# A change to a kernel

A Trainium2 kernel in Tile for eight cores. Each change is traced through the code before it is run; then its result is given, and at the end why.

## The inputs

From the reference program:

~~~python
D_MODEL = 2048
BATCH = 1
SEQ = 128
DEPTH = 2
DEC_BATCH = 1
DEC_SEQ = 128
PAST_LEN = 128
GRID_W = 64
A_WIDTH = 1024
A_HEADS = 8
A_DK = A_WIDTH // A_HEADS
A_DV = A_WIDTH // A_HEADS
B_WIDTH = 1024
B_GROUPS = 4
B_CHUNK = 128
C_GROUPS = 4
SCAN_CHUNK = 64
D_FF = 5632
CONV_W = 3
N_HGRN_LAYERS = (DEPTH + 1) // 2
IN_WIDTH_0 = 5 * A_WIDTH + 2 * B_WIDTH
IN_SPLITS = (A_WIDTH, 2 * A_WIDTH, 3 * A_WIDTH, 4 * A_WIDTH, 5 * A_WIDTH, 5 * A_WIDTH + B_WIDTH)
EPS = 1e-6
kernel_name = 'hybrid_hgrn2_gmlp_fnet_convffn_diffusion_step'
_first_inputs = setup_float32
_narrow_inputs = setup_float32
~~~

The reference program's inputs, by name, type and shape, before any split over the cores:

~~~text
x_prompt: bfloat16 [1, 128, 2048]
x_sample: bfloat16 [1, 128, 2048]
state_l0_hgrn: bfloat16 [1, 2, 8, 128, 128]
c: bfloat16 [1, 2048]
c_ctx: bfloat16 [2048]
mod_w_0: bfloat16 [2048, 12288]
mod_b_0: bfloat16 [12288]
norm1_0: bfloat16 [2048]
w_in_0: bfloat16 [2048, 7168]
hgrn_lb: bfloat16 [2, 2, 1024]
hgrn_gnorm_0: bfloat16 [128]
gmlp_vnorm_0: bfloat16 [1024]
gmlp_ws_0: bfloat16 [4, 128, 128]
gmlp_bs_0: bfloat16 [4, 128]
w_out_0: bfloat16 [2048, 2048]
norm2_0: bfloat16 [2048]
ffn_up_0: bfloat16 [2048, 11264]
ffn_conv_w_0: bfloat16 [3, 11264]
ffn_conv_b_0: bfloat16 [11264]
ffn_down_0: bfloat16 [5632, 2048]
mod_w_1: bfloat16 [2048, 12288]
mod_b_1: bfloat16 [12288]
norm1_1: bfloat16 [2048]
w_out_1: bfloat16 [2048, 2048]
norm2_1: bfloat16 [2048]
ffn_up_1: bfloat16 [2048, 11264]
ffn_conv_w_1: bfloat16 [3, 11264]
ffn_conv_b_1: bfloat16 [11264]
ffn_down_1: bfloat16 [5632, 2048]
final_norm: bfloat16 [2048]
~~~

## The kernel

This version passes the check below.

~~~python
import numpy as np
import ml_dtypes
from concourse import mybir
import concourse.bass as bass
BF = mybir.dt.bfloat16
F = mybir.dt.float32
U16 = mybir.dt.uint16
AF = mybir.ActivationFunctionType
ALU = mybir.AluOpType
EPS = 1e-6
GROUPS = [list(range(8))]
def input_shard_spec():
    return {}
def _tables():
    f = np.arange(512, dtype=np.float64)
    ang = 2 * np.pi * np.outer(f, f) / 512.0
    cc, ss = np.cos(ang) / 16.0, np.sin(ang) / 16.0
    dd = np.stack([np.concatenate([cc[:, h * 256:(h + 1) * 256], ss[:, h * 256:(h + 1) * 256]], axis=1) for h in range(2)])
    n = np.arange(128, dtype=np.float64)
    an = 2 * np.pi * np.outer(n, n) / 128.0
    sq = np.concatenate([np.cos(an) / 16.0, -np.sin(an) / 16.0], axis=1)
    j = np.arange(128)[:, None] % 64
    i = np.arange(64)[None, :]
    mf = (j <= i).astype(np.float32)
    mb = (j >= i).astype(np.float32)
    pm = np.zeros((8, 8), np.float32)
    for r in range(8):
        pm[r, (r // 2) * 2:(r // 2) * 2 + 2] = 1.0
    b = ml_dtypes.bfloat16
    return dd.astype(b), np.concatenate([sq, np.eye(128), mf, mb], axis=1).astype(b), pm
def kernel(tc, ins, outs):
    nc = tc.nc
    v, s, g, pe, sp = nc.vector, nc.scalar, nc.gpsimd, nc.tensor, nc.sync
    dft_np, const_np, pm_np = _tables()
    dft_d = nc.inline_tensor(dft_np, "dft_tab")
    const_d = nc.inline_tensor(const_np, "const_tab")
    pm_d = nc.inline_tensor(pm_np, "pair_tab")
    W2 = 4
    pid = sp.partition_id()
    vpid = v.partition_id()
    spid = s.partition_id()
    NG = 4
    from contextlib import ExitStack
    with ExitStack() as st:
        cp = st.enter_context(tc.sbuf_pool(name="cp", bufs=1))
        wp = st.enter_context(tc.sbuf_pool(name="wp", bufs=10))
        k1 = st.enter_context(tc.sbuf_pool(name="k1", bufs=1))
        kr = st.enter_context(tc.sbuf_pool(name="kr", bufs=2))
        pa = st.enter_context(tc.psum_pool(name="pa", bufs=4))
        pb = st.enter_context(tc.psum_pool(name="pb", bufs=4))
        sa = st.enter_context(ExitStack())
        ka = sa.enter_context(tc.sbuf_pool(name="ka", bufs=1))
        kp = sa.enter_context(tc.sbuf_pool(name="kpa", bufs=2))
        hist, wp2, wcnt = [], [], [0]
        def throttle(ins, n):
            hist.append((ins, n))
            room, j = 1200000, len(hist) - 1
            while j >= 0 and room >= hist[j][1]:
                room -= hist[j][1]
                j -= 1
            if j >= 0:
                tc.add_manual_dep(ins.ins, hist[j][0].ins.name, mybir.DependencyInfo(mybir.DependencyClass.Sync, mybir.DependencyReason.DATA), reason="dma depth")
        def wtile():
            wcnt[0] += 1
            if wcnt[0] > 20 and (wcnt[0] - 21) % 14 < 4:
                return wp2[0].tile([128, 4096], BF, name="v", tag="v")
            return wp.tile([128, 4096], BF, name="w", tag="w")
        def psA():
            return pa.tile([128, 512], F, name="acc", tag="acc")
        def psS():
            return pb.tile([128, 512], F, name="sm", tag="sm")
        def psT():
            return pb.tile([128, 1024], BF, name="smt", tag="sm")
        def bc_mid(ap, n):
            return ap.unsqueeze(1).to_broadcast([ap.shape[0], n, ap.shape[1]])
        ones = cp.tile([128, 1], BF, name="ones")
        v.memset(ones[:], 1.0)
        onesb = cp.tile([128, 128], BF, name="onesb")
        v.memset(onesb[:], 1.0)
        onesf = cp.tile([128, 128], F, name="onesf")
        v.memset(onesf[:], 1.0)
        mhalf = cp.tile([128, 1], F, name="mhalf")
        v.memset(mhalf[:], -0.5)
        identf = cp.tile([128, 128], F, name="identf")
        rst = cp.tile([128, 4, 33], F, name="rst")
        v.memset(rst[:], 0.0)
        v.memset(rst[:, :, 0:1], 1.0)
        fx = [ka.tile([128, 2, 4, 33], F, name=f"fx{t}") for t in range(2)]
        for t in range(2):
            v.memset(fx[t][:, 0, :, 32:33], 0.0)
            v.memset(fx[t][:, 1, :, 0:1], 0.0)
        rowsE = cp.tile([128, 128], BF, name="rowsE")
        rowsA = cp.tile([128, 128], BF, name="rowsA")
        rowsB = cp.tile([128, 128], BF, name="rowsB")
        g.memset(rowsE[:], 0.0)
        g.memset(rowsA[:], 0.0)
        g.memset(rowsB[:], 0.0)
        sct = [cp.tile([128, 2, 64], BF, name=f"sct{t}") for t in range(2)]
        vz = [cp.tile([128, 2, 128], BF, name=f"vz{t}") for t in range(2)]
        msg = [ka.tile([128, 8, 128], BF, name=f"msg{t}") for t in range(2)]
        for t in range(2):
            g.memset(msg[t][:], 0.0)
            g.memset(sct[t][:], 0.0)
            g.memset(vz[t][:], 0.0)
        wd5 = cp.tile([128, 2048], BF, name="wd5")
        g.memset(wd5[64:128, :], 0.0)
        act_ = [cp.tile([128, 6, 128], BF, name=f"act{t}") for t in range(2)]
        for t in range(2):
            g.memset(act_[t][64:128, 5, :], 0.0)
        small = []
        def load(out, in_):
            throttle(sp.dma_start(out=out, in_=in_), 2 * int(np.prod(out.shape)))
            if small:
                o, i = small.pop(0)
                sp.dma_start(out=o, in_=i)
        craw = cp.tile([128, 2, 16], BF, name="craw")
        sp.dma_start(out=craw[:, 0, :], in_=ins["c_ctx"][:].rearrange("(p k) -> p k", k=16))
        sp.dma_start(out=craw[:, 1, :], in_=ins["c"][0, :].rearrange("(p k) -> p k", k=16))
        xin = [ins["x_prompt"][0], ins["x_sample"][0]]
        xo = [cp.tile([128, 256], BF, name=f"xo{t}") for t in range(2)]
        for t in range(2):
            sp.dma_start(out=xo[t][:], in_=xin[t][:, bass.ds(pid * 256, 256)])
        consts = cp.tile([128, 512], BF, name="consts")
        sp.dma_start(out=consts[:], in_=const_d[:, :])
        v.tensor_copy(identf[:], consts[:, 256:384])
        seqC, seqS = consts[:, 0:128], consts[:, 128:256]
        ident = consts[:, 256:384]
        modw = [ins["mod_w_0"], ins["mod_w_1"]]
        def load_mod(l, j):
            w = wtile()
            wv = w[:].rearrange("p (k c) -> p k c", c=256)
            src = modw[l][:, bass.ds(pid * 256 + j * 2048, 256)].rearrange("(p k) c -> p k c", k=16)
            for h in range(NG):
                n = 16 // NG
                load(wv[:, n * h:n * h + n, :], src[:, n * h:n * h + n, :])
            return wv
        wm_sc = load_mod(0, 1)
        sp.dma_start(out=rowsE[0:12, :], in_=ins["mod_b_0"][:].rearrange("(j c) -> j c", j=6)[:, bass.ds(pid * 256, 256)].rearrange("j (a c) -> j a c", a=2))
        sp.dma_start(out=rowsE[12:14, :], in_=ins["norm1_0"][bass.ds(pid * 256, 256)].rearrange("(a c) -> a c", a=2))
        wm_sh = load_mod(0, 0)
        def row(tile, r0, src, n):
            small.append((tile[r0:r0 + n, :], src))
        row(rowsA, 34, ins["hgrn_lb"][:, :, bass.ds(pid * 128, 128)], 4)
        row(rowsA, 38, ins["hgrn_gnorm_0"][:].unsqueeze(0), 1)
        row(rowsA, 39, ins["gmlp_vnorm_0"][bass.ds(pid * 128, 128)].unsqueeze(0), 1)
        wsr = cp.tile([128, 128], BF, name="wsr")
        small.append((wsr[:], ins["gmlp_ws_0"][bass.ds(pid // 2, 1), :, :].rearrange("a p q -> (a p) q")))
        bsB = cp.tile([128, 128], BF, name="bsB")
        small.append((bsB[:], ins["gmlp_bs_0"][bass.ds(pid // 2, 1), :].to_broadcast([128, 128])))
        pm = cp.tile([128, 8], F, name="pm")
        small.append((pm[:], pm_d[bass.ds(pid, 1), :].to_broadcast([128, 8])))
        st0 = cp.tile([128, 2, 128], BF, name="st0")
        small.append((st0[:], ins["state_l0_hgrn"][0, :, bass.ds(pid, 1), :, :].rearrange("d a k v -> k (d a) v")))
        for i, nm in enumerate(["norm2_0", "norm1_1", "norm2_1", "final_norm"]):
            row(rowsA, 26 + 2 * i, ins[nm][bass.ds(pid * 256, 256)].rearrange("(a c) -> a c", a=2), 2)
        row(rowsA, 12, ins["mod_b_1"][:].rearrange("(j c) -> j c", j=6)[:, bass.ds(pid * 256, 256)].rearrange("j (a c) -> j a c", a=2), 12)
        for l in range(2):
            cw, cb = ins[f"ffn_conv_w_{l}"], ins[f"ffn_conv_b_{l}"]
            b0 = 44 * l
            for h in range(2):
                o = 5632 * h
                row(rowsB, b0 + 15 * h, cw[:, bass.ds(pid * 704 + o, 640)].rearrange("t (i c) -> t i c", c=128), 15)
                row(rowsB, b0 + 33 + 5 * h, cb[bass.ds(pid * 704 + o, 640)].rearrange("(i c) -> i c", c=128), 5)
                small.append((rowsB[b0 + 30:b0 + 33, 64 * h:64 * h + 64], cw[:, bass.ds(pid * 704 + o + 640, 64)]))
                small.append((rowsB[b0 + 43:b0 + 44, 64 * h:64 * h + 64], cb[bass.ds(pid * 704 + o + 640, 64)].unsqueeze(0)))
        vdst = [k1.tile([128, 8, 1], F, name=f"vdst{t}") for t in range(2)]
        adst = [[k1.tile([128, 2080], BF, name=f"adst{t}{i}") for i in range(3)] for t in range(2)]
        stdst = k1.tile([128, 8, 256], BF, name="stdst")
        allo = [stdst[:]] + [x[:] for x in vdst + adst[0] + adst[1]]
        cc = st.enter_context(tc.collective(replica_groups=GROUPS, shared_outs=allo, sems=29))
        semi = [0]
        def slots(tile, n):
            return tile[:, 0:8 * n].rearrange("p (r f) -> p r f", f=n)
        def bcast(dst, src, repeat=None, rearrange=None):
            sem = cc.sems[semi[0]]
            semi[0] += 1
            inc = cc.remote_dma_broadcast_einops(dst, src, remote_sem=sem, repeat=repeat, rearrange=rearrange)
            cc.wait_inc(sem, inc, acquire=[dst])
        def rsqrt(out, in_, scale):
            v.tensor_scalar(out, in_, scale, EPS, op0=ALU.mult, op1=ALU.add)
            g.tensor_tensor(out, out, mhalf[:], op=ALU.pow)
        sc = cp.tile([128, 2, 16], BF, name="sc")
        s.activation(sc[:], craw[:], AF.Silu)
        def columns(rt, nm):
            p = psT()
            pe.transpose(p[:, 0:128], rt[:], ident)
            c = cp.tile([128, 128], F, name=nm)
            v.tensor_copy(c[:], p[:, 0:128])
            return c
        colE = columns(rowsE, "colE")
        modv = [cp.tile([128, 12, 2], F, name=f"modv{l}") for l in range(2)]
        svec = [[cp.tile([128, 2, 2], F, name=f"svec{l}{i}") for i in range(2)] for l in range(2)]
        pay = [[[cp.tile([128, 260], BF, name=f"pay{t}{l}{i}") for i in range(2)] for l in range(2)] for t in range(2)]
        def mod_mm(l, j, wv):
            p = psS()
            for ct in range(2):
                for k in range(16):
                    pe.matmul(p[:, 2 * ct:2 * ct + 2], wv[:, k, ct * 128:(ct + 1) * 128], sc[:, :, k], start=k == 0, stop=k == 15)
            mb = colE[:, 2 * j:2 * j + 2] if l == 0 else colA[:, 12 + 2 * j:14 + 2 * j]
            mv = modv[l][:, 2 * j:2 * j + 2, :]
            v.tensor_tensor(mv, p[:, 0:4].rearrange("p (a b) -> p a b", b=2), mb.unsqueeze(2).to_broadcast([128, 2, 2]), op=ALU.add)
            if j in (1, 4):
                i = j // 4
                nw = colE[:, 12:14] if l + i == 0 else colA[:, 24 + 4 * l + 2 * i:26 + 4 * l + 2 * i]
                v.scalar_tensor_tensor(svec[l][i][:], mv, 1.0, nw.unsqueeze(2).to_broadcast([128, 2, 2]), op0=ALU.add, op1=ALU.mult)
            if j in (0, 3):
                for t in range(2):
                    v.tensor_copy(pay[t][l][j // 3][:, 0:258].rearrange("p (a b) -> p a b", b=129)[:, :, 128], mv[:, :, t])
        mod_mm(0, 1, wm_sc)
        mod_mm(0, 0, wm_sh)
        def residual(l, j, t, p, x, xn=None, cts=(0, 1)):
            if xn is None:
                xn = kr.tile([128, 2, 128], F, name="xr", tag=f"xr{t}", bufs=2)
            for ct in cts:
                v.scalar_tensor_tensor(xn[:, ct, :], p[:, ct * 128:(ct + 1) * 128], modv[l][:, 2 * j + ct, t:t + 1], x[:, ct, :], op0=ALU.mult, op1=ALU.add)
            return xn
        def squares(x, sqx=None, cts=(0, 1)):
            if sqx is None:
                sqx = kr.tile([128, 2, 128], BF, name="sqx", tag="sqx", bufs=3)
            s.activation(sqx[:, cts[0]:cts[-1] + 1, :], x[:, cts[0]:cts[-1] + 1, :], AF.Square)
            return sqx
        def send_ss(sqx, out):
            pss = psS()
            for ct in range(2):
                pe.matmul(pss[:, 0:1], sqx[:, ct, :], ones[:], start=ct == 0, stop=ct == 1)
            v.tensor_copy(out[:, 0:1], pss[:, 0:1])
            v.tensor_tensor(out[:, 1:2], pss[:, 0:1], out[:, 0:1], op=ALU.subtract)
        def payload(l, i, t, x, sqx=None, cts=(0, 1)):
            pl = pay[t][l][i]
            sqx = squares(x, sqx, cts)
            for ct in cts:
                v.tensor_scalar(pl[:, ct * 129:ct * 129 + 128], x[:, ct, :], svec[l][i][:, ct, t:t + 1], None, op0=ALU.mult)
            return sqx
        def send(l, i, t, sqx, dst):
            pl = pay[t][l][i]
            send_ss(sqx, pl[:, 258:260])
            bcast(slots(dst, 260), pl[:], repeat="R p f -> S p R f")
        def row_scale(dst, n):
            rq = kr.tile([128, 1], F, name="rq", tag="rq")
            v.reduce_sum(rq[:], slots(dst, n)[:, :, n - 2:n], axis=mybir.AxisListType.XY)
            rsqrt(rq[:], rq[:], 1.0 / 2048)
            return rq
        def hx_tile(dst, k, n=129):
            return slots(dst, 260)[:, k // 2, (k % 2) * 129:(k % 2) * 129 + n]
        def scales(dst):
            rq = row_scale(dst, 260)
            dg = kr.tile([128, 128], F, name="dg", tag="dg")
            v.tensor_scalar(dg[:], identf[:], rq[:], None, op0=ALU.mult)
            pr = psS()
            pe.matmul(pr[:, 0:128], onesf[:], dg[:], start=True, stop=True)
            rb = kr.tile([128, 128], F, name="rb", tag="rb")
            s.copy(rb[:], pr[:, 0:128])
            return rb
        x0T = []
        for t in range(2):
            p = psT()
            for k in range(2):
                pe.transpose(p[:, k * 128:(k + 1) * 128], xo[t][:, k * 128:(k + 1) * 128], ident)
            x0 = cp.tile([128, 2, 128], F, name=f"x0T{t}")
            v.tensor_copy(x0[:].rearrange("p a b -> p (a b)"), p[:, 0:256])
            x0T.append(x0)
        for t in range(2):
            send(0, 0, t, payload(0, 0, t, x0T[t]), adst[t][1])
        def load_wo(l):
            w = wtile()
            wv = w[:].rearrange("p (k c) -> p k c", c=256)
            src = ins[f"w_out_{l}"][:, bass.ds(pid * 256, 256)].rearrange("(k p) c -> p k c", p=128)
            for h in range(NG):
                n = 16 // NG
                load(wv[:, n * h:n * h + n, :], src[:, n * h:n * h + n, :])
            return wv
        def load_up(l):
            up = ins[f"ffn_up_{l}"]
            wA = []
            for h in range(2):
                w = wtile()
                wv = w[:].rearrange("p (k c) -> p k c", c=256)
                src = up[:, bass.ds(pid * 704 + 5632 * h, 256)].rearrange("(k p) c -> p k c", p=128)
                for q_ in range(NG):
                    n = 16 // NG
                    load(wv[:, n * q_:n * q_ + n, :], src[:, n * q_:n * q_ + n, :])
                wA.append(wv)
            wB = []
            for q_ in range(4):
                w = wtile()
                wv = w[:, 0:3584].rearrange("p (k h c) -> p k h c", h=2, c=448)
                for h in range(2):
                    src = up[:, bass.ds(pid * 704 + 5632 * h + 256, 448)].rearrange("(k p) c -> p k c", p=128)
                    for z in range(2):
                        load(wv[:, 2 * z:2 * z + 2, h, :], src[:, 4 * q_ + 2 * z:4 * q_ + 2 * z + 2, :])
                wB.append(wv)
            return wA, wB
        win = ins["w_in_0"]
        wblk = []
        for o, n in ((0, 2), (2, 2)):
            w = wtile()
            wv = w[:].rearrange("p (k c) -> p k c", c=256)
            src = win[:, bass.ds(pid * 896 + o * 128, 256)].rearrange("(k p) c -> p k c", p=128)
            for h in range(NG):
                m = 16 // NG
                load(wv[:, m * h:m * h + m, :], src[:, m * h:m * h + m, :])
            for i in range(2):
                wblk.append([wv[:, k, i * 128:(i + 1) * 128] for k in range(16)])
        wc = []
        src = win[:, bass.ds(pid * 896 + 512, 384)].rearrange("(k p) c -> p k c", p=128)
        for q_ in range(2):
            w = wtile()
            wv = w[:, 0:3072].rearrange("p (k c) -> p k c", c=384)
            for h in range(2):
                load(wv[:, 4 * h:4 * h + 4, :], src[:, 8 * q_ + 4 * h:8 * q_ + 4 * h + 4, :])
            wc.append(wv)
        for i in range(3):
            wblk.append([wc[k // 8][:, k % 8, i * 128:(i + 1) * 128] for k in range(16)])
        rcv = [slots(adst[t][2], 128) for t in range(2)]
        mixw = [load_mod(0, j) for j in (2, 4, 3)] + [load_wo(0)]
        wts0 = load_up(0)
        E_ = mybir.EngineType
        st.enter_context(tc.manual_schedule(engines={E_.PE, E_.DVE, E_.Activation, E_.Pool}))
        rbs = [None, None]
        def evac(t, grp, p):
            rb = rbs[t]
            n = len(grp)
            pv = p[:, 0:129 * n].rearrange("p (i c) -> p i c", c=129)
            wsh = kp.tile([128, 3], F, name="wsh", tag="wsh")
            v.tensor_copy(wsh[:, 0:n], pv[:, :, 128])
            pu = kp.tile([128, 3, 128], F, name="pu", tag="pu")
            v.tensor_tensor(pu[:, 0:n, :], pv[:, :, 0:128], bc_mid(rb[:], n), op=ALU.mult)
            for j, i in enumerate(grp):
                if j == 0 or (t == 0 and j == 1 and n == 3):
                    v.tensor_scalar(msg[t][:, bass.ds((vpid * 7 + i) % 8, 1), :], pu[:, j:j + 1, :], wsh[:, j:j + 1], None, op0=ALU.add)
                else:
                    s.activation(msg[t][:, bass.ds((spid * 7 + i) % 8, 1), :], pu[:, j:j + 1, :], AF.Identity, bias=wsh[:, j:j + 1])
        def small_vectors():
            colA = columns(rowsA, "colA")
            p = psT()
            pe.transpose(p[:, 0:128], wsr[:], ident)
            wsT = cp.tile([128, 128], BF, name="wsT")
            v.tensor_copy(wsT[:], p[:, 0:128])
            lb4 = colA[:, 34:38].rearrange("p (d l) -> p d l", l=2)
            lbd = cp.tile([128, 2], F, name="lbd")
            v.tensor_tensor(lbd[:].unsqueeze(2), lb4[:, :, 0:1], lb4[:, :, 1:2], op=ALU.subtract)
            s.activation(lbd[:], lbd[:], AF.Tanh, scale=0.5)
            lb = [cp.tile([128, 2], F, name=f"lb{i}") for i in range(3)]
            v.tensor_scalar(lb[0][:], lbd[:], -0.25, 0.25, op0=ALU.mult, op1=ALU.add)
            v.tensor_scalar(lb[1][:], lbd[:], 0.25, 0.75, op0=ALU.mult, op1=ALU.add)
            v.tensor_scalar(lb[2][:], lbd[:], 0.25, -0.25, op0=ALU.mult, op1=ALU.add)
            gn5 = cp.tile([128, 2], F, name="gn5")
            v.tensor_scalar(gn5[:, 0:1], colA[:, 38:39], float(128 ** -0.5), None, op0=ALU.mult)
            v.tensor_scalar(gn5[:, 1:2], colA[:, 39:40], 0.5, None, op0=ALU.mult)
            return colA, wsT, lb, gn5
        for gi, grp in enumerate(((0, 1), (2, 3), (4, 5, 6))):
            pt_ = [psA(), psA()]
            for ch in range(4):
                for t in range(2):
                    for j, i in enumerate(grp):
                        for k in range(4 * ch, 4 * ch + 4):
                            pe.matmul(pt_[t][:, j * 129:(j + 1) * 129], wblk[i][k], hx_tile(adst[t][1], k), start=k == 0 and j == 0, stop=k == 15 and j == len(grp) - 1)
                if gi == 0 and ch >= 2:
                    rbs[ch - 2] = scales(adst[ch - 2][1])
            if gi == 1:
                colA, wsT, (lbo, lbt, lbn), gn5 = small_vectors()
            for t in range(2):
                evac(t, grp, pt_[t])
                if gi == 2:
                    bcast(rcv[t], msg[t][:].rearrange("p s c -> p (s c)"), rearrange="R p (S c) -> S p R c")
        def typ(t, b, pr):
            return rcv[t][:, bass.ds((pr + (b + 1)) // 8 + b, 1), :]
        def sub(tile, off, dims):
            a = tile[:]
            return bass.AP(tensor=a.tensor, offset=a.offset + off, ap=[list(a.ap[0])] + dims)
        def cut_(tile, off, ds, cs):
            return sub(tile, off, [[ds, 2], [cs, 2], [1, 32]])
        first = (0, 1)
        abt, fsb_ = [None, None], [None]
        def gla(t):
            FX = fx[t]
            E = kp.tile([128, 2, 128], F, name="E", tag="E")
            for i, b in enumerate((1, 2)):
                s.activation(E[:, i:i + 1, :], typ(t, b, spid), AF.Tanh, scale=0.5)
            iv = kp.tile([128, 2, 128], BF, name="iv", tag="iv")
            for i, b in enumerate((3, 6)):
                v.tensor_copy(iv[:, i:i + 1, :], typ(t, b, vpid))
            psc = psA()
            v.memset(psc[:, 0:128], 0.0)
            pv = psT()
            for i in range(2):
                pe.transpose(pv[:, i * 128:(i + 1) * 128], iv[:, i, :], ident)
            KK = kp.tile([128, 2, 128], F, name="KK", tag="KK")
            for d in range(2):
                v.tensor_scalar(sub(FX, d * 66, [[33, 2], [133, 2], [1, 32]]), E[:, d, :].rearrange("p (c h t) -> p c h t", h=2, c=2), lbo[:, d:d + 1], lbt[:, d:d + 1], op0=ALU.mult, op1=ALU.add)
            xg = kp.tile([128, 2, 128], F, name="xg", tag="xg")
            s.copy(xg[:, 0, :], pv[:, 128:256])
            s.copy(xg[:, 1:2, :], typ(t, 5, spid))
            x2 = kp.tile([128, 2, 128], F, name="x2", tag="x2")
            s.activation(x2[:], xg[:], AF.Square)
            s.activation(x2[:], x2[:], AF.Identity, scale=0.044715, bias=onesf[:, 0:1])
            g.tensor_tensor(x2[:], x2[:], xg[:], op=ALU.mult)
            for d in range(2):
                s.activation(KK[:, d, :], E[:, d, :], AF.Identity, scale=lbn[:, d:d + 1], bias=lbo[:, d:d + 1])
            q = kp.tile([128, 128], F, name="q", tag="q")
            s.activation(q[:].unsqueeze(1), typ(t, 0, spid), AF.Silu)
            s.activation(x2[:], x2[:], AF.Tanh, scale=0.7978845608028654)
            yield
            H = kp.tile([128, 2, 4, 33], F, name="H", tag="H")
            rs_ = rst[:].rearrange("p a b -> p (a b)")
            v.tensor_tensor_scan(sub(H, 132, [[1, 132]]), sub(FX, 132, [[1, 132]]), rs_, 0.0, op0=ALU.mult, op1=ALU.add)
            v.tensor_tensor_scan(sub(H, 131, [[-1, 132]]), sub(FX, 131, [[-1, 132]]), rs_, 0.0, op0=ALU.mult, op1=ALU.add)
            R = kp.tile([128, 2, 4, 33], F, name="R", tag="R")
            v.tensor_scalar(R[:], H[:], 1e-37, None, op0=ALU.max)
            K = kp.tile([128, 2, 128], BF, name="K", tag="K")
            Q = kp.tile([128, 2, 128], BF, name="Q", tag="Q")
            yield
            v.reciprocal(cut_(R, 133, -67, 33), cut_(R, 133, -67, 33))
            v.tensor_tensor(cut_(K, 0, 160, 64), cut_(H, 1, 197, 33), cut_(KK, 0, 160, 64), op=ALU.mult)
            v.tensor_tensor(cut_(K, 32, 96, 64), cut_(R, 133, -67, 33), cut_(KK, 32, 96, 64), op=ALU.mult)
            pk = psT()
            for d in range(2):
                pe.transpose(pk[:, d * 128:(d + 1) * 128], K[:, d, :], ident)
            gl = kp.tile([128, 2, 128], F, name="gl", tag="gl")
            v.scalar_tensor_tensor(gl[:], x2[:], 1.0, xg[:], op0=ALU.add, op1=ALU.mult)
            V = vz[t]
            for c in range(2):
                s.copy(V[64 * c:64 * c + 64, c, :], pv[64 * c:64 * c + 64, 0:128])
            KT = kp.tile([128, 2, 128], BF, name="KT", tag="KT")
            s.copy(KT[:].rearrange("p a b -> p (a b)"), pk[:, 0:256])
            vss = kp.tile([128, 1], F, name="vss", tag="vss")
            vj = kp.tile([128, 128], F, name="vj", tag="vj")
            s.activation(vj[:], gl[:, 0, :], AF.Square, accum_out=vss[:])
            bcast(vdst[t][:], vss[:], repeat="R p f -> S p R f")
            yield
            v.tensor_tensor(cut_(Q, 32, 96, 64), cut_(H, 133, -67, 33), cut_(q, 32, -32, 64), op=ALU.mult)
            v.reciprocal(cut_(R, 1, 197, 33), cut_(R, 1, 197, 33))
            v.tensor_tensor(cut_(Q, 0, 160, 64), cut_(R, 1, 197, 33), cut_(q, 0, 32, 64), op=ALU.mult)
            SC1 = kp.tile([128, 2, 2], F, name="SC1", tag="SC1")
            v.tensor_tensor(SC1[:].rearrange("p a b -> p (a b)"), H[:, 0, :, 0], H[:, 1, :, 32], op=ALU.mult)
            b2 = kp.tile([128, 2, 2], F, name="b2", tag="b2")
            v.tensor_tensor(b2[:, 0, :], sub(H, 164, [[-65, 2]]), sub(H, 33, [[197, 2]]), op=ALU.mult)
            def dec(i, d, c):
                if i == 1:
                    return SC1[:, d, c:c + 1]
                return H[:, 0, 2 * d + c, 0:1] if (i == 0) == (d == 0) else H[:, 1, 2 * d + c, 32:33]
            sq1 = kp.tile([128, 2, 128], BF, name="sq1", tag="sq1")
            sq0 = kp.tile([128, 2, 128], BF, name="sq0", tag="sq0")
            sx = kp.tile([128, 2, 128], BF, name="sx", tag="sx")
            if t == 1:
                v.tensor_tensor(b2[:, 1, :], sub(SC1, 0, [[3, 2]]), sub(H, 33, [[197, 2]]), op=ALU.mult)
                for d in range(2):
                    v.tensor_scalar(sq0[:, d, :], st0[:, d, :], dec(0, d, first[d]), None, op0=ALU.mult)
                    v.tensor_scalar(sx[:, d, :], st0[:, d, :], b2[:, 1, d:d + 1], None, op0=ALU.mult)
            yield
            pkv = psA()
            kvr = pkv[:].rearrange("p (d c x) -> p d c x", d=2, c=2)
            for d in range(2):
                if t == 1:
                    pe.matmul(kvr[:, d, first[d], :], KT[:, d, :], V[:, first[d], :], start=True, stop=True)
                else:
                    pe.matmul(kvr[:, d, :, :], KT[:, d, :], V[:], start=True, stop=True)
            for d in range(2):
                for c in range(2):
                    for hf in range(2):
                        j0 = 64 * c + 32 * hf
                        full = hf == d
                        i0 = 0 if full else 32 * hf
                        n = 64 if full else 32
                        pe.matmul(psc[j0:j0 + 32, 64 * d + i0:64 * d + i0 + n], K[:, d, j0:j0 + 32], Q[:, d, 64 * c + i0:64 * c + i0 + n], start=True, stop=True, tile_position=(0, j0))
            for d in range(2):
                if t == 0:
                    v.tensor_scalar(sq1[:, d, :], kvr[:, d, first[d], :], b2[:, 0, d:d + 1], None, op0=ALU.mult)
                else:
                    v.scalar_tensor_tensor(sq1[:, d, :], kvr[:, d, first[d], :], b2[:, 0, d:d + 1], sx[:, d, :], op0=ALU.mult, op1=ALU.add)
            v.copy_predicated(sct[t][:].rearrange("p d i -> p (d i)"), consts[:, 384:512].bitcast(U16), psc[:, 0:128])
            sg = kp.tile([128, 128], F, name="sg", tag="sg")
            s.activation(sg[:].unsqueeze(1), typ(t, 4, spid), AF.Silu)
            yield
            po = psA()
            for c in range(2):
                r_ = slice(64 * c, 64 * c + 64)
                mm = [(V[:, c, :], sct[t][:, d, :]) for d in range(2)]
                for d in range(2):
                    if c != first[d]:
                        mm.append((sq1[:, d, :], Q[:, d, r_]))
                    elif t == 1:
                        mm.append((sq0[:, d, :], Q[:, d, r_]))
                for n_, (lw, rw) in enumerate(mm):
                    pe.matmul(po[:, r_], lw, rw, start=n_ == 0, stop=n_ == len(mm) - 1)
            sqo = kp.tile([128, 128], BF, name="sqo", tag="sqo")
            s.activation(sqo[:], po[:, 0:128], AF.Square)
            prs = psS()
            pe.matmul(prs[:, 0:1], sqo[:], ones[:], start=True, stop=True)
            to = kp.tile([128, 128], F, name="to", tag="to")
            v.scalar_tensor_tensor(to[:], po[:, 0:128], gn5[:, 0:1], sg[:], op0=ALU.mult, op1=ALU.mult)
            yield
            vs2 = kp.tile([128, 1], F, name="vs2", tag="vs2")
            v8 = kp.tile([128, 8], F, name="v8", tag="v8")
            v.scalar_tensor_tensor(v8[:], vdst[t][:].rearrange("p a b -> p (a b)"), 1.0, pm[:], op0=ALU.mult, op1=ALU.mult, accum_out=vs2[:])
            rsqrt(vs2[:], vs2[:], 1.0 / 1024)
            ro = kp.tile([128, 1], F, name="ro", tag="ro")
            v.tensor_scalar(ro[:], prs[:, 0:1], 1.0 / 128 / 128, EPS, op0=ALU.mult, op1=ALU.add)
            g.tensor_tensor(ro[:], ro[:], mhalf[:], op=ALU.pow)
            yield
            vn = kp.tile([128, 128], BF, name="vn", tag="vn")
            v.tensor_scalar(vn[:], gl[:, 0, :], vs2[:], None, op0=ALU.mult)
            pm_ = psS()
            pe.matmul(pm_[:, 0:128], vn[:], wsT[:], start=True, stop=True)
            do = kp.tile([128, 128], F, name="do", tag="do")
            v.tensor_scalar(do[:], identf[:], ro[:], None, op0=ALU.mult)
            rs = psS()
            pe.matmul(rs[:, 0:128], onesf[:], do[:], start=True, stop=True)
            yield
            ab = k1.tile([128, 2, 128], BF, name=f"ab{t}")
            mx = kp.tile([128, 128], F, name="mx", tag="mx")
            v.scalar_tensor_tensor(mx[:], pm_[:, 0:128], gn5[:, 1:2], bsB[:], op0=ALU.mult, op1=ALU.add)
            v.scalar_tensor_tensor(ab[:, 1, :], mx[:], 0.5, gl[:, 1, :], op0=ALU.mult, op1=ALU.mult)
            v.tensor_tensor(ab[:, 0, :], to[:], rs[:, 0:128], op=ALU.mult)
            bcast(slots(adst[t][0], 256), ab[:].rearrange("p a b -> p (a b)"), repeat="R p f -> S p R f")
            if t == 0:
                yield
                fs = kp.tile([128, 2, 128], F, name="fs", tag="fs", bufs=1)
                fsb = k1.tile([128, 2, 128], BF, name="fsb")
                sd = kp.tile([128, 2], F, name="sd", tag="sd")
                for d in range(2):
                    c0, c1 = first[d], 1 - first[d]
                    v.tensor_tensor(sd[:, d:d + 1], dec(2, d, c0), dec(1, d, c1), op=ALU.mult)
                    v.tensor_scalar(fs[:, d, :], kvr[:, d, c0, :], sd[:, d:d + 1], None, op0=ALU.mult)
                    v.scalar_tensor_tensor(fsb[:, d, :], kvr[:, d, c1, :], dec(2, d, c1), fs[:, d, :], op0=ALU.mult, op1=ALU.add)
                fsb_[0] = fsb
        def ag_tile(dst, k):
            return slots(dst, 256)[:, k // 2, (k % 2) * 128:(k % 2) * 128 + 128]
        def out_proj(l, t, wv, dst):
            p = psS()
            for ct in range(2):
                for k in range(16):
                    wk = (k % 2) * 8 + k // 2 if l == 0 else k
                    pe.matmul(p[:, ct * 128:(ct + 1) * 128], wv[:, wk, ct * 128:(ct + 1) * 128], ag_tile(dst, k), start=k == 0, stop=k == 15)
            return p
        def load_down(l):
            dn = ins[f"ffn_down_{l}"]
            wd = []
            for i in range(3):
                if i < 2:
                    w = wtile()
                    wv = w[:].rearrange("p (k c) -> p k c", c=2048)
                else:
                    w = wtile()
                    wv = w[:, 0:2048].unsqueeze(1)
                for k in range(2 if i < 2 else 1):
                    kk = 2 * i + k
                    load(wv[:, k, :], dn[bass.ds(pid * 704 + kk * 128, 128), :])
                    wd.append(wv[:, k, :])
            load(wd5[0:64, :], dn[bass.ds(pid * 704 + 640, 64), :])
            wd.append(wd5[:])
            return wd
        def up_steps(l, t, wts, dst):
            wA, wB = wts
            act = act_[t]
            base = 44 * l
            r = 1 if t == 0 else 2
            T = 128 // r
            ps_ = {}
            def lhs(half, tile, k):
                if tile < 2:
                    return wA[half][:, k, tile * 128:(tile + 1) * 128]
                return wB[k // 4][:, k % 4, half, (tile - 2) * 128:(tile - 1) * 128]
            def col(kind, half, tile):
                if tile == 5:
                    c = base + (30 + kind if kind < 3 else 43)
                else:
                    c = base + (15 * half + kind * 5 + tile if kind < 3 else 33 + 5 * half + tile)
                return colB[:, c:c + 1]
            def groups(gi):
                return [(0, gi), (1, gi)] + ([(2, 5)] if gi == 0 else [])
            def step(gi):
                grp = groups(gi)
                p = ps_[gi] = psA()
                for i, (half, tile) in enumerate(grp):
                    for k in range(16):
                        if half == 2:
                            for h in range(2):
                                pe.matmul(p[64 * h:64 * h + 64, i * 129:(i + 1) * 129], wB[k // 4][:, k % 4, h, 384:448], hx_tile(dst, k), start=k == 0, stop=k == 15)
                        else:
                            pe.matmul(p[:, i * 129:(i + 1) * 129], lhs(half, tile, k), hx_tile(dst, k), start=k == 0, stop=k == 15)
            def scale():
                ps_["rb"] = scales(dst)
            def evac(gi):
                grp = groups(gi)
                n = len(grp)
                p = ps_[gi]
                cv = kp.tile([128, 3, 128], F, name="cv", tag="cv", bufs=3)
                pv = p[:, 0:129 * n].rearrange("p (i c) -> p i c", c=129)
                wsh = kp.tile([128, 3], F, name="wsh", tag="wsh")
                pu = kp.tile([128, 3, 128], F, name="pu", tag="puF", bufs=3)
                for a, b in ((0, 1), (1, 2)) if gi == 4 else ((0, n),):
                    v.tensor_copy(wsh[:, a:b], pv[:, a:b, 128])
                    v.tensor_tensor(pu[:, a:b, :], pv[:, a:b, 0:128], bc_mid(ps_["rb"][:], b - a), op=ALU.mult)
                    for i in range(a, b):
                        s.activation(pu[:, i, :], pu[:, i, :], AF.Identity, bias=wsh[:, i:i + 1])
                        half, tile = grp[i]
                        s.activation(cv[:, i, :], pu[:, i, :], AF.Identity, scale=col(1, half, tile), bias=col(3, half, tile))
                ps_[gi] = (grp, pu, cv)
            def taps(gi):
                grp, pu, cv = ps_[gi]
                n = len(grp)
                for tap in (0, 2):
                    for i, (half, tile) in enumerate(grp):
                        ur = pu[:, i, :].rearrange("p (r t) -> p r t", r=r)
                        orr = cv[:, i, :].rearrange("p (r t) -> p r t", r=r)
                        if tap == 0:
                            v.scalar_tensor_tensor(orr[:, :, 1:T], ur[:, :, 0:T - 1], col(0, half, tile), orr[:, :, 1:T], op0=ALU.mult, op1=ALU.add)
                        else:
                            v.scalar_tensor_tensor(orr[:, :, 0:T - 1], ur[:, :, 1:T], col(2, half, tile), orr[:, :, 0:T - 1], op0=ALU.mult, op1=ALU.add)
                ps_[gi] = parts = [(128, cv[:, 0, :], cv[:, 1, :], act[:, gi, :])]
                if n == 3:
                    vm = kp.tile([64, 128], F, name="vm", tag="vm")
                    v.tensor_copy(vm[:], cv[64:128, 2, :])
                    parts.append((64, cv[0:64, 2, :], vm[:], act[0:64, 5, :]))
                for z, (np_, gt, vl, o) in enumerate(parts):
                    e = kp.tile([128, 128], F, name="e", tag="e", bufs=3)
                    s.activation(e[0:np_, :], gt, AF.Silu)
                    parts[z] = (np_, e, vl, o)
            def mults(gi):
                for np_, e, vl, o in ps_[gi]:
                    v.tensor_tensor(o, e[0:np_, :], vl, op=ALU.mult)
            def pipe(gi):
                if gi < 5:
                    evac(gi)
                if gi >= 2:
                    mults(gi - 2)
                if gi >= 1:
                    taps(gi - 1)
                if gi == 5:
                    mults(4)
            return act, [lambda gi=gi: step(gi) for gi in range(5)], [lambda gi=gi: pipe(gi) for gi in range(6)], scale
        def half(dst, h, n=128):
            return dst[:, 1024 * h:1024 * h + 8 * n].rearrange("p (r f) -> p r f", f=n)
        def down_steps(l, t, wd, act, dst):
            part = k1.tile([128, 2048], BF, name="part", tag=f"part{t}")
            ps_ = {}
            def step(i):
                if i == 0:
                    for b in range(4):
                        ps_[b] = psA()
                for b in range(4):
                    w = wd[i].rearrange("p (s h c) -> p h s c", h=2, c=128)[:, b // 2, 4 * (b % 2):4 * (b % 2) + 4, :]
                    pe.matmul(ps_[b][:], act[:, i, :], w, start=i == 0, stop=i == 4)
            def evac():
                for b in range(4):
                    if b % 2:
                        v.tensor_copy(part[:, 512 * b:512 * b + 512], ps_[b][:])
                        h = b // 2
                        bcast(half(dst, h), part[:, 1024 * h:1024 * h + 1024], rearrange="R p (S c) -> S p R c")
                    else:
                        s.copy(part[:, 512 * b:512 * b + 512], ps_[b][:])
            return [lambda i=i: step(i) for i in (0, 5, 1, 2, 3, 4)], evac
        def ffn_sum(l, t, dst, x, xn, h):
            p = psS()
            for R in range(8):
                pe.matmul(p[:, 128 * h:128 * h + 128], half(dst, h)[:, R, :], ident, start=R == 0, stop=R == 7)
            return residual(l, 5, t, p, x, xn, (h,))
        def fourier_a(t, src):
            hg = kp.tile([128, 2, 2, 129], BF, name="hg", tag="hg")
            v.tensor_copy(hg[:].rearrange("p a b c -> p a (b c)"), slots(src, 260)[:, bass.ds(vpid // 2 * 2, 2), 0:258])
            rq = row_scale(src, 260)
            py = psS()
            for k in range(4):
                pe.matmul(py[:], hg[:, k // 2, k % 2, 0:128], dft[:, k, :], start=k == 0, stop=k == 3)
            pz = psS()
            for ct in range(2):
                for k in range(4):
                    pe.matmul(pz[:, ct:ct + 1], dft[:, k, ct * 128:(ct + 1) * 128], hg[:, k // 2, k % 2, 128:129], start=k == 0, stop=k == 3)
            sz = kp.tile([128, 2], F, name="sz", tag="sz")
            v.tensor_scalar(sz[:], pz[:, 0:2], 8.0, None, op0=ALU.mult)
            y = kp.tile([128, 512], BF, name="y", tag="y")
            s.activation(y[:], py[:], AF.Identity, scale=rq[:])
            return y, sz
        def fourier_b(t, y, sz, dst):
            pf = psS()
            for ct in range(2):
                pe.matmul(pf[:, ct * 128:(ct + 1) * 128], y[:, ct * 128:(ct + 1) * 128], seqC, start=True, stop=False)
                pe.matmul(pf[:, ct * 128:(ct + 1) * 128], y[:, 256 + ct * 128:256 + (ct + 1) * 128], seqS, start=False, stop=True)
            ft = kp.tile([128, 2, 128], BF, name="ft", tag="ft")
            pfv = pf[:, 0:256].rearrange("p (a b) -> p a b", b=128)
            v.tensor_copy(ft[:], pfv)
            v.tensor_tensor(ft[:, :, 0], pfv[:, :, 0], sz[:], op=ALU.add)
            bcast(slots(dst, 256), ft[:].rearrange("p a b -> p (a b)"), repeat="R p f -> S p R f")
        def last(t):
            src, dst = adst[t][0], adst[t][1]
            xo_, sx_, xg, xf, pt = [None], [None], [], [], []
            def l1(h):
                xo_[0] = ffn_sum(1, t, src, x[t], xo_[0], h)
                sx_[0] = squares(xo_[0], sx_[0], (h,))
                xf.append(kp.tile([128, 128], BF, name="xf", tag=f"xf{t}"))
                v.tensor_scalar(xf[h][:], xo_[0][:, h, :], colA[:, 32 + h:33 + h], None, op0=ALU.mult)
            def l2(h):
                xg.append(kp.tile([128, 128 + 2 * h], BF, name="xgo", tag=f"xgo{h}"))
                pt = psT()
                pe.transpose(pt[:, 0:128], xf[h][:], ident)
                v.tensor_copy(xg[h][:, 0:128], pt[:, 0:128])
                if h:
                    send_ss(sx_[0], xg[1][:, 128:130])
                bcast(half(dst, h, 128 + 2 * h), xg[h][:], repeat="R p f -> S p R f")
            def l3():
                rq = kr.tile([128, 1], F, name="rq", tag="rq")
                v.reduce_sum(rq[:], half(dst, 1, 130)[:, :, 128:130], axis=mybir.AxisListType.XY)
                rsqrt(rq[:], rq[:], 1.0 / 2048)
                yo = k1.tile([128, 8, 2, 128], BF, name="yo", tag=f"part{t}")
                for q_ in range(2):
                    r4 = slice(4 * q_, 4 * q_ + 4)
                    for h in range(2):
                        v.tensor_scalar(yo[:, r4, h, :], half(dst, h, 128 + 2 * h)[:, r4, 0:128], rq[:], None, op0=ALU.mult)
                    sp.dma_start(out=outs[t][0, :, 1024 * q_:1024 * q_ + 1024], in_=yo[:, r4, :, :].rearrange("p a b c -> p (a b c)"))
            return lambda: l1(0), lambda: l1(1), lambda: l2(0), lambda: l2(1), l3
        x = [None, None]
        tmp = {}
        gs = [gla(0), gla(1)]
        def out1(t):
            tmp[t] = out_proj(0, t, mixw[3], adst[t][0])
        def out1b(t):
            x[t] = residual(0, 2, t, tmp[t], x0T[t])
            tmp[t] = payload(0, 1, t, x[t])
        def out2(t):
            send(0, 1, t, tmp[t], adst[t][1])
        def mixers(order):
            for a in order:
                if a in mixj:
                    mod_mm(0, a, mixj[a])
                else:
                    next(gs[a - 10], None)
        mixj = {2: mixw[0], 4: mixw[1], 3: mixw[2]}
        mixers((2, 4, 10, 3, 10, 10, 10, 11, 10, 11, 10, 10, 11, 10, 10, 11, 11, 11, 11))
        out1(0)
        mixers((11,))
        out1b(0)
        out2(0)
        mixers((11, 10))
        sa.close()
        k1 = st.enter_context(tc.sbuf_pool(name="kb", bufs=1, reuse_waits="tile"))
        kp = st.enter_context(tc.sbuf_pool(name="kpb", bufs=2, reuse_waits="tile"))
        wp2.append(st.enter_context(tc.sbuf_pool(name="wp2", bufs=W2, reuse_waits="tile")))
        while small:
            o, i = small.pop(0)
            sp.dma_start(out=o, in_=i)
        colB = columns(rowsB, "colB")
        def run(steps):
            for f_ in steps:
                f_()
        wd0 = load_down(0)
        w05 = load_mod(0, 5)
        m1 = {}
        m1[1] = load_mod(1, 1)
        m1[0] = load_mod(1, 0)
        dft = k1.tile([128, 4, 512], BF, name="dft")
        load(dft[:], dft_d[bass.ds(pid % 2, 1), :, :].rearrange("a (k p) f -> p (a k) f", p=128))
        m1[2] = load_mod(1, 2)
        wo1 = load_wo(1)
        m1[4] = load_mod(1, 4)
        m1[3] = load_mod(1, 3)
        def chain(t):
            a, b, c = adst[t][0], adst[t][1], adst[t][2]
            xn = [None]
            def c1(h):
                xn[0] = ffn_sum(0, t, c, x[t], xn[0], h)
                tmp[t] = payload(1, 0, t, xn[0], tmp[t] if h else None, (h,))
                if h:
                    x[t] = xn[0]
            def c2():
                send(1, 0, t, tmp[t], a)
            def c3():
                tmp[t] = fourier_a(t, a)
            def c4():
                fourier_b(t, *tmp[t], b)
            def c5():
                x[t] = residual(1, 2, t, out_proj(1, t, wo1, b), x[t])
                tmp[t] = payload(1, 1, t, x[t])
            def c6():
                send(1, 1, t, tmp[t], c)
            return lambda: c1(0), lambda: c1(1), c2, c3, c4, c5, c6
        def m(j):
            return lambda: mod_mm(1, j, m1[j])
        def states():
            bcast(stdst[:], fsb_[0][:].rearrange("p a b -> p (a b)"), repeat="R p f -> S p R f")
        def store_states():
            for d in range(2):
                sp.dma_start(out=outs[2][0, d].rearrange("r k v -> k r v"), in_=stdst[:].rearrange("p r (d v) -> p r d v", d=2)[:, :, d, :])
        ap, uP, eP, sP = up_steps(0, 0, wts0, adst[0][1])
        as_, uS, eS, sS = up_steps(0, 1, wts0, adst[1][1])
        dP, fP = down_steps(0, 0, wd0, ap, adst[0][2])
        dS, fS = down_steps(0, 1, wd0, as_, adst[1][2])
        c = chain(0)
        run([uP[0], sP, lambda: out1(1), lambda: out1b(1), eP[0], uP[1], lambda: out2(1), eP[1], uP[2], eP[2], uP[3], eP[3], uP[4], eP[4],
             dP[0], dP[1], dP[2], dP[3], eP[5], dP[4], dP[5], fP, lambda: mod_mm(0, 5, w05), m(1)])
        run([c[0], c[1], m(0), c[2], uS[0], sS, c[3], eS[0], m(2), c[4], uS[1], eS[1], uS[2], eS[2], m(4), c[5], m(3), c[6],
             uS[3], eS[3], uS[4], eS[4], dS[0], dS[1], dS[2], dS[3], eS[5], dS[4], dS[5], fS])
        wts1 = load_up(1)
        wd1 = load_down(1)
        w15 = load_mod(1, 5)
        ap, uP, eP, sP = up_steps(1, 0, wts1, adst[0][2])
        as_, uS, eS, sS = up_steps(1, 1, wts1, adst[1][2])
        dP, fP = down_steps(1, 0, wd1, ap, adst[0][0])
        dS, fS = down_steps(1, 1, wd1, as_, adst[1][0])
        c = chain(1)
        f0, f1 = last(0), last(1)
        run([uP[0], sP, c[0], c[1], eP[0], uP[1], c[2], eP[1], uP[2], eP[2], uP[3], eP[3], c[3], c[4], uP[4], eP[4], states,
             dP[0], dP[1], c[5], dP[2], dP[3], eP[5], dP[4], c[6], dP[5], fP, lambda: mod_mm(1, 5, w15),
             uS[0], sS, f0[0], f0[1], eS[0], uS[1], f0[2], f0[3], eS[1], uS[2], eS[2], uS[3], eS[3], uS[4], eS[4],
             dS[0], dS[1], dS[2], dS[3], eS[5], dS[4], dS[5], fS, f0[4], f1[0], f1[1], f1[2], f1[3]])
        store_states()
        f1[4]()
~~~

## The check

Each version is built for the chip and then run in the instruction-level simulator with its race detector on. The run must end, and the outputs must be finite and agree with the reference within bounds. A version can fail by a data race, a semaphore race, a deadlock, NaN or inf, wrong values, a read of memory that it has not written, or a refusal by the build. The simulator fills memory that was never written with NaN and refuses most reads of bytes that still belong to an earlier tile. Tile gives a tile its slot at its first write; tiles of one tag take their slots in the order in which the code first writes them, while other ready work may be reordered; a deadlock over slots is found when the kernel is built.

## Change 1, to the kernel above

~~~diff
--- before.py
+++ after.py
@@ -568,7 +568,7 @@
                     c = base + (15 * half + kind * 5 + tile if kind < 3 else 33 + 5 * half + tile)
                 return colB[:, c:c + 1]
             def groups(gi):
-                return [(0, gi), (1, gi)] + ([(2, 5)] if gi == 0 else [])
+                return [(0, gi), (1, gi)] + ([(2, 5)] if gi == 3 else [])
             def step(gi):
                 grp = groups(gi)
                 p = ps_[gi] = psA()
@@ -650,7 +650,7 @@
                         bcast(half(dst, h), part[:, 1024 * h:1024 * h + 1024], rearrange="R p (S c) -> S p R c")
                     else:
                         s.copy(part[:, 512 * b:512 * b + 512], ps_[b][:])
-            return [lambda i=i: step(i) for i in (0, 5, 1, 2, 3, 4)], evac
+            return [lambda i=i: step(i) for i in (0, 1, 2, 5, 3, 4)], evac
         def ffn_sum(l, t, dst, x, xn, h):
             p = psS()
             for R in range(8):
~~~

### Trace

1. The diff, hunk by hunk.
   - Hunk 1, `groups(gi)` in `up_steps`: the third entry `(2, 5)`, the 64-column remainder of both halves, moves from gi 0 to gi 3. This touches the `acc` PSUM tile of `step(0)` and `step(3)`, the `cv`/`pu`/`wsh` columns, the `vm` and `e` tiles, and the time at which `act[0:64, 5, :]` is written.
   - Hunk 2, `down_steps`: the list of steps goes from `(0, 5, 1, 2, 3, 4)` to `(0, 1, 2, 5, 3, 4)`. This touches the order in which `act[:, i, :]` and `wd[i]` are read into the four accumulation banks.

2. Hunk 1, PSUM width. Group 3 now has n=3, so `p[:, i*129:(i+1)*129]` ends at 387 fp32 columns, 1548 bytes, inside one 2 KiB bank. Group 0 ends at 258. The remainder's matmuls write partitions 0-63 and 64-127 with `start=k == 0`. Does that start harm columns 0-257? Per the Trainium skill's PSUM page, a first matmul clears bits over the bank and its quadrants, not data. Items 0 and 1 have run all 16 k by then, and the two h halves lie in different quadrants. This closes.

3. Hunk 1, `evac`. Every tile is shaped for three (`cv` `[128, 3, 128]`, `wsh` `[128, 3]`). For gi=3 the range is `((0, n),)` with n=3. The special split is `gi == 4`, where n stays 2, so it covers both entries. `col(kind, 2, 5)` takes the `tile == 5` branch and gives base+30..32 or base+43, which does not depend on gi. This closes.

4. Hunk 1, ring tags. `taps(3)` in `pipe(4)` now first writes two `e` tiles; `pipe(5)` runs `mults(3)`, then `taps(4)` writes one more, then `mults(4)`. In `pipe(4)`, `mults(2)` reads its single `e` before `taps(3)`. With `bufs=3`, each recycled slot has its reader earlier in the code. `vm` is read in `mults(3)` and has two slots, with one allocation per pass. For `cv` (bufs 3), the readers of group 3 finish before group 0 of the next pass allocates. No slot cycle is visible.

5. Hunk 1, who writes `act[0:64, 5, :]`, and when. The line is `parts.append((64, ..., act[0:64, 5, :]))` under `n == 3`, and the store is in `mults`. `pipe(gi)` calls `mults(gi - 2)`, so groups 0, 1, 2 are stored in pipes 2, 3, 4. Group 3 is stored in `pipe(5)`, that is `eP[5]`, as group 4 is. Before the change chunk 5 was stored with group 0, in `eP[2]`.

6. Hunk 2, accumulation flags. `start=i == 0` remains on the first step and `stop=i == 4` on the last; `ps_[b]` is allocated at i=0. Step 5 in fourth place is a plain accumulate on the same banks. This closes.

7. Hunk 2 against the run list: `dP[0], dP[1], dP[2], dP[3], eP[5], dP[4], dP[5]`. The indices are now
   - dP[0] = step(0), dP[1] = step(1), dP[2] = step(2): chunks 0-2, stored by `eP[4]` at the latest. Good.
   - dP[3] = step(5): reads `act[:, 5, :]`, all 128 partitions, before `eP[5]` in the code.
   - dP[4] = step(3), dP[5] = step(4): after `eP[5]`. Good.

   Is `act[0:64, 5, :]` written by anything else before the first such dP[3]? The only other writer is `g.memset(act_[t][64:128, 5, :], 0.0)`, which covers the upper half only. `act_` lies in `cp` with its own name per t, and layer 0, t=0 is the first pass. So partitions 0-63 of chunk 5 have never been written.

8. Could scheduling put the store first? Dependencies follow traced order, so the later `mults(3)` becomes a write after that read, and PE is under `manual_schedule`. PE has no reason to wait for it, so there is no deadlock and no race: the read and the write are ordered, the wrong way round.

9. Effect. `pe.matmul(ps_[b][:], act[:, i, :], w, ...)` takes 64 unwritten partitions as its stationary operand, which the simulator holds as NaN. Zero rows in `wd5[64:128, :]` do not cover partitions 0-63. All four banks would be NaN, then `part`, then the broadcast. In layer 1 the same step would read layer 0's stale chunk, but the first pass fails before that. The passes for t=1 use `dS[3]` before `eS[5]` and have the same fault.

10. Weighing. Group width, flags and rings close. The certain fault on every schedule is layer 0, t=0, `dP[3]` reading `act_[0][0:64, 5, :]` before its only writer in `eP[5]`. The forecast is a failure as a read of memory never written; NaN in the output is the second reading of the same fault, as its consequence.

Verdict before the run: it reads memory that it has not written, or goes out of bounds (chance of passing: 2 in 100).

### Result

The version read memory that it had not written, or went out of bounds.

~~~text
concourse.bass_interp.WorkerFailure: Worker process crashed during simulation: 1 (exit code 1), 2 (exit code 1), 3 (exit code 1), 4 (exit code 1), 5 (exit code 1), 6 (exit code 1), 7 (exit code 1), 8 (exit code 1)
Worker 1 raised RuntimeError: Attempt to read data for sbuf tensor act0_162 (id: 24) accessed memory that's partially uninitialized
(The other workers' errors are in this exception's `raised`, and on stderr.)
~~~

## Trying a fix

Steps 5 and 7 found it: `act0` is `act_[0]`, and `dP[3]`, now `step(5)`, reads rows 0-63 of chunk 5 before `mults(3)` in `eP[5]` writes them. Only chunks 0-2 exist by then, so `pipe(5)` must come before the fourth down step in all four run lists.

~~~diff
--- before.py
+++ after.py
@@ -788,7 +788,7 @@
         c = chain(0)
         run([uP[0], sP, lambda: out1(1), lambda: out1b(1), eP[0], uP[1], lambda: out2(1), eP[1], uP[2], eP[2], uP[3], eP[3], uP[4], eP[4],
-             dP[0], dP[1], dP[2], dP[3], eP[5], dP[4], dP[5], fP, lambda: mod_mm(0, 5, w05), m(1)])
+             dP[0], dP[1], dP[2], eP[5], dP[3], dP[4], dP[5], fP, lambda: mod_mm(0, 5, w05), m(1)])
         run([c[0], c[1], m(0), c[2], uS[0], sS, c[3], eS[0], m(2), c[4], uS[1], eS[1], uS[2], eS[2], m(4), c[5], m(3), c[6],
-             uS[3], eS[3], uS[4], eS[4], dS[0], dS[1], dS[2], dS[3], eS[5], dS[4], dS[5], fS])
+             uS[3], eS[3], uS[4], eS[4], dS[0], dS[1], dS[2], eS[5], dS[3], dS[4], dS[5], fS])
         wts1 = load_up(1)
         wd1 = load_down(1)
@@ -801,7 +801,7 @@
         f0, f1 = last(0), last(1)
         run([uP[0], sP, c[0], c[1], eP[0], uP[1], c[2], eP[1], uP[2], eP[2], uP[3], eP[3], c[3], c[4], uP[4], eP[4], states,
-             dP[0], dP[1], c[5], dP[2], dP[3], eP[5], dP[4], c[6], dP[5], fP, lambda: mod_mm(1, 5, w15),
+             dP[0], dP[1], c[5], dP[2], eP[5], dP[3], dP[4], c[6], dP[5], fP, lambda: mod_mm(1, 5, w15),
              uS[0], sS, f0[0], f0[1], eS[0], uS[1], f0[2], f0[3], eS[1], uS[2], eS[2], uS[3], eS[3], uS[4], eS[4],
-             dS[0], dS[1], dS[2], dS[3], eS[5], dS[4], dS[5], fS, f0[4], f1[0], f1[1], f1[2], f1[3]])
+             dS[0], dS[1], dS[2], eS[5], dS[3], dS[4], dS[5], fS, f0[4], f1[0], f1[1], f1[2], f1[3]])
         store_states()
         f1[4]()
~~~

Each list now stores chunks 3, 5 and 4 in `pipe(5)` before `step(5)`, `step(3)` and `step(4)` read them. `pipe(5)` takes no PSUM tile and needs nothing from the down steps, so the four open `acc` banks cause no wait cycle. The `e`, `cv` and `vm` rings keep their allocation order, and `start` and `stop` still fall on the first and last steps. What remains is a small risk of a second fault hidden by the early stop. Chance of passing: 93 in 100.

The patched version passed the check.

The run confirms the new order in both layers and for both `t`; the patched version was not run on a chip. It cures the fault: each down step follows the store it reads, and the moved remainder and step list stay. Given up is the fourth down step before `pipe(5)`. The try counts "all four run lists", but there are three `run` lists; what they hold is four passes of down steps, two of them in the last list. Its "must come before" is too strong: `mults(3)` at the end of `pipe(4)` would serve too. No hunk was tested alone.

## Why change 1 failed

Dependencies follow the traced order, so a read traced before the only writer of its bytes is not held for that writer. This comes from the code's order with the message. Before the change, `gi == 0` put the store in `eP[2]`, ahead of every down step.

A chip would be harmed: the matmul would multiply whatever those 64 partitions held, and the nonzero rows `wd5[0:64, :]` would carry it into the sums.

The trace in hindsight. Steps 5 and 7 decided it. The result settles step 10's choice between an unwritten read and NaN: the read was refused first.

Step 8 rests on dependencies that follow traced order, and both the message and the patched version's pass agree with it. Step 9's layer 1 remark, stale data from layer 0, was not run.

To carry over. When a group is moved to another turn of a software pipeline, or its consumer is reordered, compute the turn in which the store is issued (here `gi - 2`, so two turns later) and compare it with the consumer's place in the run list, first pass first.
